# A change to a kernel

A Trainium2 kernel in raw Bass. Each change is traced through the code before it is run; then its result is given, and at the end why.

## The inputs

From the reference program:

~~~python
D_MODEL = 1024
BATCH = 1
SEQ = 256
DEPTH = 2
GDN_HEADS = 8
GDN_DK = 128
GDN_DV = 128
GDN_QK = GDN_HEADS * GDN_DK
GDN_WIDTH = GDN_HEADS * GDN_DV
GDN_CONV_CH = 2 * GDN_QK + GDN_WIDTH
CONV_WIDTH = 5
CHUNK = 64
DIFF_HEADS = 8
DIFF_DH = 64
DIFF_DV = 2 * DIFF_DH
DIFF_QK = DIFF_HEADS * 2 * DIFF_DH
DIFF_WIDTH = DIFF_HEADS * DIFF_DV
Q_BLOCK = 128
ROPE_THETA = 500000.0
ROPE_DIM = DIFF_DH // 4
EPS = 1e-6
_SEG = (GDN_QK, GDN_QK, GDN_WIDTH, 4 * GDN_HEADS, GDN_WIDTH,
        DIFF_QK, DIFF_QK, DIFF_WIDTH, DIFF_WIDTH, D_MODEL, D_MODEL)
N_IN = sum(_SEG)
SPLIT_IDX = tuple(sum(_SEG[:i + 1]) for i in range(len(_SEG) - 1))
DEPTH_2 = 1
MIX_WIDTH = D_MODEL
POOL_WIDTH = MIX_WIDTH // 2
POOL_WINDOWS = (2, 4, 8, 16)
N_POOL_GROUPS = len(POOL_WINDOWS)
POOL_GROUP_DIM = POOL_WIDTH // N_POOL_GROUPS
ATTN_WIDTH = MIX_WIDTH - POOL_WIDTH
HEAD_DIM = 64
N_ATTN_HEADS = ATTN_WIDTH // HEAD_DIM
DILATED_BRANCHES = ((128, 1), (512, 4), (2048, 16))
ATTN_BLOCK = 128
def setup_inputs(seed=0):
    out = dict(first_inputs(seed))
    for name, value in second_inputs(seed + 1).items():
        if name != "x":
            out[name + "_2"] = value
    return out
def setup_inputs(seed=0):
    import zlib
    import numpy as np
    out = dict(_drawn_inputs(seed))
    spreads = {}
    factors = {'diff_subln_w': 3.834,
     'b_router_2': 2.678,
     'b_gate_up_2': 8.0,
     'b_down_2': 8.0,
     'g_ple_2': 7.592}
    for name, (base, spread) in spreads.items():
        noise = np.random.default_rng([zlib.crc32(name.encode()), seed]).standard_normal(out[name].shape)
        drawn = base * np.exp(spread * noise) if base else spread * noise
        out[name] = __import__('jax').numpy.asarray(drawn.astype(out[name].dtype))
    for name, factor in factors.items():
        out[name] = (out[name] * factor).astype(out[name].dtype)
    return out
~~~

## The kernel

This version passes the check below. Parts that the changes do not touch are left out, as marked.

~~~python
import math
from contextlib import ExitStack
import numpy as np
import concourse.bass as bass
from concourse import mybir
F32 = mybir.dt.float32
I32 = mybir.dt.int32
ALU = mybir.AluOpType
ACT = mybir.ActivationFunctionType
AXX = mybir.AxisListType.X
P = 128
S = 256
NT = S // P
D = 1024
KC = D // P
DEPTH = 2
H = 8
PAIRS = 4
NB = 512
CH = 3 * D
CB = CH // P
TAPS = 5
# ... lines 23 to 28 left out
BASE = 16
LOW, TOP = 4, 3
EPS = 1e-6
NE = 32
# ... lines 33 to 40 left out
DIFF_SCALE = 64 ** -0.5
C_ID, C_TRI, C_STRICT, C_IOTA, C_LVL = 0, 128, 384, 512, 640
C_M16 = C_LVL + TOP * 2 * P
C_BLK = C_M16 + 2 * P
# ... lines 45 to 51 stand in the diff
    j = np.arange(P)[:, None]
# ... lines 53 to 93 left out
def block_kernel(nc, a, out):
    ctx = ExitStack()
    with ctx:
# ... lines 97 to 99 left out
        def s(name):
            if name not in sems:
                sems[name] = ctx.enter_context(nc.semaphore(name))
            return sems[name]
# ... lines 104 to 110 stand in the diff
        def await_once(eng, signal):
            for name, signals in ONCE.items():
                if signal in signals:
                    eng.wait_ge(s(name), signals.index(signal) + 1)
# ... lines 115 to 119 left out
            def do(self, ins):
                self.n += 1
                ins.then_inc(self.sem, 1)
            def fence(self, but=0):
                self.eng.wait_ge(self.sem, self.base + self.n - but)
            def link(self, ins):
                self.do(ins)
                self.fence()
# ... lines 128 to 140 left out
        hT = sb("hT", [P, KC, S])
        c_main = sb("c_main_sb", [P, C_N])
        ident = c_main[:, C_ID:C_ID + P]
# ... lines 144 to 153 left out
        ones = sb("ones", [P, P])
        vec = sb("vec", [P, V_N])
        conv_wT = sb("conv_wT", [P, DEPTH * TAPS * CB])
        small = sb("small", [P, 64])
# ... lines 158 to 163 stand in the diff
        sinb = sb("sinb", [P, NT, ROPE_HALF])
        wab = sb("wab", [P, DEPTH * KC * 4 * H])
        ab = sb("ab", [P, 4, NT, H])
# ... lines 167 to 174 left out
        rel = sb("rel", [33, H])
        pos_i = sb("pos_i", [P, NT], I32)
        scratch = nc.dram_tensor("bias_scratch", (H, P, NB), F32).ap()
        rows_scratch = nc.dram_tensor("rows_scratch", (2 * H * 4, P), F32).ap()
        region = sb("region", [P, 19552 + KC * NB])
        def view(at, n):
            return region[:, at:at + n]
        qb, kb, vb = (view(n * NT * D, NT * D).rearrange("p (t c) -> p t c", t=NT) for n in range(3))
# ... lines 183 to 189 left out
        mT = view(6144, KC * S).rearrange("p (k t) -> p k t", k=KC)
        W0 = 12384
        def wk(n, k=1):
            return view(W0 + int(n * NB), int(k * NB))
# ... lines 194 to 200 left out
        def qkv_unit(u):
            return conv_b[:, 2 * u:2 * u + 2, PAD:PAD + S]
# ... lines 203 to 216 left out
        Lc, Uc = (wk(10 + n).rearrange("p (d k c) -> p d k c", d=2, c=BASE) for n in range(2))
# ... lines 218 to 223 stand in the diff
        T, V = units(T_f), units(V_f)
# ... lines 225 to 232 left out
        mz, zc = wk(19), wk(20)
        mg = [wk(n) for n in (4, 5, 12, 13)]
        z2 = view(0, 4096).rearrange("p (s t c) -> p s t c", s=4, t=NT)
        xn2 = view(4096, 2048).rearrange("p (t c) -> p t c", t=NT)
# ... lines 237 to 239 left out
        count = view(11264, 512)
# ... lines 241 to 247 stand in the diff
        h2 = view(0, 2048).rearrange("p (t c) -> p t c", t=NT)
# ... lines 249 to 252 left out
        gm, uc, sg, ysb = (view(4608 + n * NB, NB) for n in range(4))
# ... lines 254 to 260 left out
        logits, m_gt, m_eq, msk, gates, pre0, pre1, ranks = (te(8128 + 64 * n) for n in range(8))
# ... lines 262 to 267 left out
        brow = view(9568, 32)
        b_down = view(9600, 1024)
        grow = view(6144, 1024)
        ptok = view(11648, 512).rearrange("p (t c) -> p t c", t=NT)
        pT = view(12160, 512).rearrange("p (k t) -> p k t", k=2)
        pl = [view(12672 + n * NB, NB) for n in range(4)]
        xn3 = view(14720, 2048).rearrange("p (t c) -> p t c", t=NT)
        grow_l = view(16768, 1024)
        pb = [ctx.enter_context(nc.psum_tensor(f"bank{n}", [P, NB], F32)) for n in range(8)]
        block = ctx.enter_context(nc.Block())
        LAYER_TILES, seen = [], [0] * SLOTS
        for pos in range(26):
# ... lines 280 to 300 left out
        def tile_read(l, pos):
# ... lines 302 to 307 left out
            if pos < 24:
# ... lines 309 to 315 stand in the diff
                sp.dma_start(dst, src, **kw).then_inc(s(name), 16)
# ... lines 317 to 324 stand in the diff
                load(wab[:, l * 256:(l + 1) * 256].rearrange("p (k n) -> p k n", k=KC),
                     a["w_in"][l, :, AB:AB + 4 * H].rearrange(lay, p=P), "const_in")
                for off, n, src in ((R_GDN, P, a["gdn_norm_w"][l:l + 1, :]), (R_SUB, P, a["diff_subln_w"][l:l + 1, :]),
# ... lines 328 to 330 left out
                    load(rows[:, l * R_N + off:l * R_N + off + n], src.broadcast_to([P, n]), "const_in")
# ... lines 332 to 337 stand in the diff
                load(dst, src, f"w_in_slot{slot}")
                read[slot] = reader
            for l in range(DEPTH):
                for pos in range(26):
                    slot = LAYER_TILES[pos][0]
                    load_tile(slot_w(slot), tile_src(l, pos).rearrange(lay, p=P), slot, tile_read(l, pos))
                    if pos == 4:
                        sp.wait_ge(s("gpT_sb"), l + 1)
                        load(rows_scratch, gpT, "rows_stored")
                        sp.wait_ge(s("rows_stored"), 16 * (l + 1))
# ... lines 348 to 355 stand in the diff
                          ("z2_ps", 2 * (n + 1)))
# ... lines 357 to 360 left out
            sp.wait_ge(s("x_added"), 4 * DEPTH)
# ... lines 362 to 371 stand in the diff
            def bias_rows_in(row):
# ... lines 373 to 415 left out
            sp.wait_ge(s("stored"), 16 * NT)
        @block.tensor
        def _(pe):
            def w_wait(l, pos):
# ... lines 420 to 431 stand in the diff
                for k in range(n_k):
                    mm = pe.matmul(dst, lhs(k), w(k), start=(k == 0), stop=(k == n_k - 1))
                return mm
            def blk(ap):
                return lambda t, k: ap[:, t, k * P:(k + 1) * P]
# ... lines 437 to 439 left out
            for l in range(DEPTH):
                last = pe.transpose(pb[1][:, l * P:l * P + TAPS * CB], wk(0)[0:TAPS * CB, (1 + l) * P:(2 + l) * P],
                                    ident[0:TAPS * CB, 0:TAPS * CB])
            last.then_inc(once("vec_ps"), 1)
# ... lines 444 to 451 stand in the diff
                mm.then_inc(s("ab_ps"), 1)
                for u in range(12):
                    if u % 2 == 0:
                        w = w_wait(l, u // 2)
                    if u >= 4:
                        pe.wait_ge(s("qkv_sb"), l * 12 + u - 3)
                    for b in range(2):
# ... lines 459 to 464 stand in the diff
                            g_d = ab[:, 2 + d, :, :].rearrange("p t h -> p (t h)")
# ... lines 466 to 649 left out
                for g in range(2):
# ... lines 651 to 655 left out
                    for kind in range(2):
                        w = w_wait(l, 18 + 4 * g + kind)
                        src = (yaT, ybT)[kind]
                        for t in range(NT):
                            if g == 1:
# ... lines 661 to 682 stand in the diff
                    slot = MIX_SLOTS[u // 2]
                    pe.wait_ge(s(f"w_in_slot{slot}"), 16 * LOADED[slot])
                if u >= 4:
                    pe.wait_ge(s("z2_sb_act" if t == 0 else "z2_sb_dve"), (u - 4) // 2 + 1)
# ... lines 687 to 738 left out
            mm.then_inc(once("boutT_ps"), 1)
            await_once(pe, "boutT")
            for u in range(4):
                t, slot = u // 2, MIX_SLOTS[4 + u % 2]
# ... lines 743 to 750 stand in the diff
            mm.then_inc(once("logits_ps"), 1)
            await_once(pe, "mask_sb")
# ... lines 753 to 776 left out
            def combine():
                for hf in range(2):
                    for t in range(NT):
                        mm = pe.matmul(pb[4 + 2 * t + hf][:, :], CT[hf * 64:(hf + 1) * 64, t, :], ysb[hf * 64:(hf + 1) * 64, :],
# ... lines 781 to 786 stand in the diff
            pe.wait_ge(s("rounds_known"), 1)
            rounds = pe.value_load(rounds_i[0:1, 0:1], min_val=1, max_val=ROUNDS)
            n_items = pe.snap(rounds * NE)
            with pe.Fori(0, n_items) as i:
# ... lines 791 to 822 left out
                for j in range(2):
# ... lines 824 to 828 left out
                                           start=(j == 0 and c == 0), stop=(j == 1 and c == 3))
# ... lines 830 to 844 stand in the diff
                for g in range(2):
                    if t == 0:
                        pe.wait_ge(s(f"w_in_slot{g}"), 16 * (LOADED[g] + 1 + n_items))
                    product(pb[2 * g + t][:, :], lambda k: hT[:, k, t * P:(t + 1) * P], lambda k: slot_w(g)[:, k, :]).then_inc(s("ple_ps"), 1)
# ... lines 849 to 851 left out
        def _(act):
            me = Steps(act, "act_steps")
            in_layer = Steps(act, "act_layer_steps")
            in_head = Steps(act, "act_head_steps")
            in_merge = Steps(act, "act_merge_steps")
            def copies16(n, scale):
                for j, kp in enumerate((0, 2)):
                    act.wait_ge(s("tr_ps"), 4 * n + kp + 1)
                    for kk in range(2):
                        k = 2 * kp + kk
                        dst, sc = scale(k)
                        last = act.activation(dst, pb[kp][:, kk * S:(kk + 1) * S], ACT.Copy, scale=sc)
                    last.then_inc(s("tr_act"), 1)
            def row_rstd(steps, junk, added=None):
                for t in range(NT):
                    if added:
                        act.wait_ge(s(added), 2 * (t + 1))
                    steps.do(act.activation(junk[:, t, :], x[:, t, :], ACT.Square, accum_out=ss[:, t:t + 1]))
                steps.fence()
                ss_rstd(steps)
# ... lines 872 to 889 left out
            for t in range(NT):
# ... lines 891 to 902 stand in the diff
                in_layer.do(act.activation(ab_t[:, 1], ab_t[:, 1], ACT.Ln, bias=one1))
                in_layer.do(act.activation(ab[:, 0:2], ab[:, 0:2], ACT.Exp, scale=-1.0))
                act.activation(ea[:, :, :], rows[:, l * R_N + R_ALOG:l * R_N + R_ALOG + 16].rearrange("p (d h) -> p d h", d=2),
                               ACT.Exp).then_inc(s("ab_exp"), 1)
# ... lines 907 to 916 left out
                def unit_rnorms(i):
# ... lines 918 to 920 left out
                    act.activation(qk_rn[i % 2], pb[6 + i % 2][:, :], ACT.Ln, bias=eps).then_inc(s("qk_ln"), 1)
                    act.wait_ge(s("qk_ln"), l * 8 + i + 1)
                    act.activation(qk_rn[i % 2], qk_rn[i % 2], ACT.Exp, scale=-0.5).then_inc(s("qk_rn"), 1)
                def decay_exp(n):
# ... lines 925 to 932 stand in the diff
# ... lines 933 to 936 left out
                act.activation(gend[:, :], gend[:, :], ACT.Exp).then_inc(s("gcum_sb"), 1)
                for n in range(4):
                    decay_exp(n)
# ... lines 940 to 946 stand in the diff
# ... lines 947 to 1036 left out
                def gate_exps(g, t):
# ... lines 1038 to 1044 left out
                    for m in range(2):
                        last = act.activation(mg[2 * t + m], mg[2 * t + m], ACT.Exp, scale=-1.0)
                    last.then_inc(s("merge_exp"), 1)
                gate_exps(0, 0)
                copies16(4 * l + 1, lambda k: (yaT[:, k, :], 1.0))
                copies16(4 * l + 2, lambda k: (ybT[:, k, :], 1.0))
                gate_exps(0, 1)
                for t in range(NT):
                    gate_exps(1, t)
                copies16(4 * l + 3, lambda k: (mT[:, k, :], 1.0))
                for t in range(NT):
# ... lines 1056 to 1076 stand in the diff
            await_once(act, "pmix_ps")
            for g in range(4):
                last = act.activation(mixT[:, g, :], pb[2 + g // 2][:, (g % 2) * S:(g % 2 + 1) * S], ACT.Copy,
                                      scale=vec[:, V_POOL + g:V_POOL + g + 1])
# ... lines 1081 to 1087 left out
            for i in range(PAIRS):
# ... lines 1089 to 1099 left out
                for m in range(2):
                    last = act.activation(aT2[:, 4 * m:4 * m + 4, :], units(pb[3 + m][:, :]), ACT.Copy)
                last.then_inc(s("at_pT"), 1)
# ... lines 1103 to 1110 stand in the diff
            last.then_inc(once("gate_exp"), 1)
            await_once(act, "gatesT_ps")
            act.activation(gatesT[0:NE, :], pb[2][0:NE, 0:2 * P], ACT.Copy).then_inc(once("gatesT"), 1)
# ... lines 1114 to 1124 left out
            with act.Fori(0, n_items) as i:
                act.wait_ge(s("g_clamped"), i + 1)
                act.activation(sg, gm, ACT.Sigmoid, scale=1.702).then_inc(s("sig"), 1)
                gathered(i + 2)
                turned(i + 2)
# ... lines 1130 to 1139 stand in the diff
                me.link(act.activation(rstd[:, t:t + 1], ss[:, t:t + 1], ACT.Ln, bias=eps, scale=1.0 / D))
                act.activation(rstd[:, t:t + 1], rstd[:, t:t + 1], ACT.Exp, scale=-0.5).then_inc(s("rstd"), 1)
            for u in range(4):
                act.wait_ge(s("ple_low"), u + 1)
# ... lines 1144 to 1150 left out
        def _(dve):
            me = Steps(dve, "dve_steps")
            in_layer = Steps(dve, "dve_layer_steps")
            in_conv = Steps(dve, "dve_conv_steps")
            in_diff = Steps(dve, "dve_diff_steps")
            in_dil = Steps(dve, "dve_dil_steps")
            in_moe = Steps(dve, "dve_moe_steps")
            def copies16(n, scale):
                for kp in (1, 3):
                    dve.wait_ge(s("tr_ps"), 4 * n + kp + 1)
                    for kk in range(2):
                        dst, sc = scale(2 * kp + kk)
# ... lines 1163 to 1176 stand in the diff
            me.fence()
            me.link(dve.memset(one1, 1.0))
            dve.wait_ge(s("const_in"), 16 * NCONST)
            me.link(dve.tensor_copy(cosb[:, :, 0:1], pos_i[:, :].unsqueeze(2)))
            dve.tensor_scalar(ones[:, 0:1], ones[:, 0:1], 1.0, None, ALU.mult).then_inc(once("ones_set"), 1)
# ... lines 1182 to 1196 left out
            dve.tensor_scalar(sinb[:, :, :], sinb[:, :, :], 1.0, None, ALU.mult).then_inc(once("angles"), 1)
# ... lines 1198 to 1204 left out
            dve.tensor_scalar(lam_s, lam_s, 1.0, None, ALU.mult).then_inc(once("lam_sums"), 1)
            await_once(dve, "lam_exp")
            lam2 = lam_s.rearrange("p (l a) -> p l a", a=2)
            me.link(dve.tensor_tensor(neg_lam.unsqueeze(2), lam2[:, :, 1:2], lam2[:, :, 0:1], ALU.subtract))
# ... lines 1209 to 1220 stand in the diff
                z = ab[:, 2:4]
# ... lines 1222 to 1228 left out
                in_layer.link(dve.tensor_tensor(ab_t[:, 0], ab_t[:, 0], ab_t[:, 1], ALU.add))
# ... lines 1230 to 1235 stand in the diff
                        dve.wait_ge(s("silu_sb"), l * 12 + u - 1)
                    for j in range(TAPS):
                        for m in range(2):
                            b = 2 * u + m
                            src, dst = conv_b[:, b, j:j + S], conv_o[u % 2][:, m * S:(m + 1) * S]
# ... lines 1241 to 1251 left out
                def silu_unit(u):
# ... lines 1253 to 1260 stand in the diff
                        dve.wait_ge(s("gcum_ps"), l + 1)
# ... lines 1262 to 1443 left out
                def z_clamp(n):
# ... lines 1445 to 1451 stand in the diff
                        ins = dve.tensor_tensor(conv_b[:, (m + 1) * H + n, PAD:PAD + S], mz[:, m * S:(m + 1) * S], zc[:, m * S:(m + 1) * S], ALU.mult)
# ... lines 1453 to 1497 left out
                def gate_clamp(g, t):
# ... lines 1499 to 1506 stand in the diff
                    for m in range(2):
                        in_layer.do(dve.tensor_tensor(mg[2 * t + m], mg[2 * t + m], pb[2 * m + t][:, :], ALU.mult))
                    in_layer.fence()
                    dve.tensor_tensor(qb[:, t, g * NB:(g + 1) * NB], mg[2 * t], mg[2 * t + 1], ALU.add).then_inc(s("merged"), 1)
# ... lines 1511 to 1516 left out
                for t in range(NT):
                    gate_clamp(1, t)
                for t in range(NT):
                    gate_merge(1, t)
                copies16(4 * l + 3, lambda k: (mT[:, k, :], None))
                for u in range(4):
                    dve.wait_ge(s("xo_ps"), 4 * l + u + 1)
                    xs = x[:, u // 2, (u % 2) * NB:(u % 2 + 1) * NB]
# ... lines 1525 to 1538 stand in the diff
                    dve.wait_ge(s("at_pT_ps"), n - 1)
# ... lines 1540 to 1566 left out
            for u in range(4):
                dve.wait_ge(s("xm_ps"), u + 1)
                xs = x[:, u // 2, (u % 2) * NB:(u % 2 + 1) * NB]
# ... lines 1570 to 1585 stand in the diff
            dve.tensor_scalar(rt[:, 0:2].unsqueeze(2), top8[:, :, 0:1], -1.0, None, ALU.mult).then_inc(once("top_neg"), 1)
# ... lines 1587 to 1593 left out
            for sh in (1, 2, 4, 8, 16):
                r2.do(dve.tensor_copy(dst[:, :, 0:sh], src[:, :, 0:sh]))
                r2.link(dve.tensor_tensor(dst[:, :, sh:NE], src[:, :, sh:NE], src[:, :, 0:NE - sh], ALU.add))
                src, dst = dst, (pre1 if dst is pre0 else pre0)
            for t in range(NT):
# ... lines 1599 to 1604 stand in the diff
            r2.link(dve.tensor_reduce(rt[:, 6:8], gates, AXX, ALU.add))
# ... lines 1606 to 1649 left out
            for u in range(4):
# ... lines 1651 to 1667 stand in the diff
                if u < 3:
# ... lines 1669 to 1714 left out
~~~

## The check

Each version is built for the chip and then run in the instruction-level simulator with its race detector on. The run must end, and the outputs must be finite and agree with the reference within bounds. A version can fail by a data race, a semaphore race, a deadlock, NaN or inf, wrong values, a read of memory that it has not written, or a refusal by the build. The simulator fills memory that was never written with NaN and refuses most reads of bytes that still belong to an earlier tile.

## Change 1, to the kernel above

~~~diff
--- before.py
+++ after.py
@@ -45,7 +45,7 @@
 C_ID16 = C_BLK + P
 C_MISC = C_ID16 + BASE
 C_N = C_MISC + 12
-V_NORM, V_MIX, V_FFN, V_PLE, V_POOL, V_N = 0, 16, 24, 32, 40, 44
+V_NORM, V_MIX, V_FFN, V_PLE, V_FIN, V_POOL, V_N = 0, 16, 24, 32, 40, 48, 52
 V_BANK = (0, 0, 1)
 GATE_BANKS = ((4, 6), (5, 7))
 def shape_constants():
@@ -104,7 +104,7 @@
         ONCE = {
             "pe_once": ("vec_ps", "pool_ps", "pmix_ps", "boutT_ps", "logits_ps", "rank_ps", "gatesT_ps", "pT_ps"),
             "act_once": ("sincos", "vec_sb", "lam_exp", "pooled", "pmixed", "boutT", "gate_exp", "gatesT", "pT_sb"),
-            "dve_once": ("ones_set", "angles", "lam_sums", "top_neg", "mask_sb", "gates_sb"),
+            "dve_once": ("ones_set", "angles", "lam_sums", "mix_gain", "top_neg", "mask_sb", "gates_sb"),
         }
         def once(signal):
             return next(s(name) for name, signals in ONCE.items() if signal in signals)
@@ -158,6 +158,7 @@
         eps, one1, ss, rstd = small[:, 0:1], small[:, 1:2], small[:, 4:6], small[:, 6:8]
         st_o, rs_o = small[:, 8:10], small[:, 10:12]
         mx, nmx, ssum, rsum = small[:, 12:16], small[:, 16:20], small[:, 20:24], small[:, 24:28]
+        rstd2, r12 = small[:, 38:40], small[:, 40:42]
         lam_s, neg_lam = small[:, 28:32], small[:, 32:34]
         st_d, rs_d = small[:, 34:36], small[:, 36:38]
         cosb = sb("cosb", [P, NT, ROPE_HALF])
@@ -218,6 +219,9 @@
         Bc = [wk(n).rearrange("p (d k c) -> p d k c", d=2, c=BASE) for n in (12, 20)]
         tc = wk(21).rearrange("p (d k c) -> p d k c", d=2, c=BASE)
         gp, gpT = wk(15)[:, 0:64], wk(15)[0:64, 64:64 + P]
+        rr_in, rr = wk(16, 0.5).rearrange("p (t c) -> p t c", t=NT), wk(16.5, 0.5)
+        bucket = wk(13)[0:33, :]
+        bias_at = [17, 18, 19, 20, 21, 10, 11, 12]
         Us_f = [wk(n) for n in range(2)]
         Us = [units(f) for f in Us_f]
         T_f, V_f = wk(2), wk(3)
@@ -241,7 +245,6 @@
         wpool = view(11776, 512).rearrange("p (g c) -> p g c", g=4)
         bout = view(12288, 1024)
         bias2 = view(13312, 4096)
-        bucket = view(17920, NB)[0:33, :]
         qkT2 = view(17920, 512)
         aT2 = units(view(18432, 1024))
         p2 = [view(4096 + n * 1024, 1024) for n in range(2)]
@@ -309,7 +312,7 @@
                 return "merge_ps1", l * 8 + pos - 15
             return "xo_ps", l * 4 + pos - 21
         lay = "(k p) n -> p k n"
-        NCONST = 7 + DEPTH * 7 + 2
+        NCONST = 8 + DEPTH * 7 + 2
         @block.sync
         def _(sp):
             def load(dst, src, name, **kw):
@@ -317,8 +320,9 @@
             load(c_main[:, :], a["c_main"], "const_in")
             load(x[:, :, :], a["x"][0].rearrange("(t p) c -> p t c", p=P), "const_in")
             load(wk(0)[V_NORM:V_MIX, 0:P], a["norm_w"].rearrange("l (k p) -> (l k) p", p=P), "const_in")
-            for row, name in ((V_MIX, "g_mix_2"), (V_FFN, "g_ffn_2"), (V_PLE, "g_ple_2")):
-                load(wk(0)[row:row + 8, 0:P], a[name].rearrange("l (k p) -> (l k) p", p=P), "const_in")
+            for row, name in ((V_MIX, "g_mix_2"), (V_FFN, "g_ffn_2"), (V_PLE, "g_ple_2"), (V_FIN, "final_norm_w")):
+                src = a[name] if name != "final_norm_w" else a[name].rearrange("(l n) -> l n", l=1)
+                load(wk(0)[row:row + 8, 0:P], src.rearrange("l (k p) -> (l k) p", p=P), "const_in")
             load(wk(0)[V_POOL:V_N, 0:P], a["pool_scale_2"].rearrange("l (k p) -> (l k) p", p=P), "const_in")
             for l in range(DEPTH):
                 load(wk(0)[0:TAPS * CB, (1 + l) * P:(2 + l) * P], a["conv_w"][l].rearrange("w (b p) -> (w b) p", p=P), "const_in")
@@ -332,6 +336,7 @@
             load(rel[0:32, :], a["rel_bias_2"], "const_in")
             load(pos_i[:, :], a["positions"][0].rearrange("(t p) -> p t", p=P), "const_in", allow_slow_non_contiguous=True)
             read = {}
+            load(bucket, a["c_bucket"], "bucket_in")
             def load_tile(dst, src, slot, reader):
                 if slot in read:
                     sp.wait_ge(s(read[slot][0]), read[slot][1])
@@ -348,8 +353,12 @@
                         for rows_of, dst, name in ((0, E_all, "g_rows_in"), (4 * H, LT_all, "b_rows_in")):
                             load(dst.rearrange("p h u c -> p (h u c)"),
                                  rows_scratch[rows_of:rows_of + 4 * H, :].rearrange("(o r) c -> o (r c)", o=1).broadcast_to([P, 4 * H * P]), name)
+                    if l == 0 and pos == 6:
+                        sp.wait_ge(s("bias_rows"), H)
+                        for h0, h1 in ((0, 5), (5, H)):
+                            load(scratch[h0:h1].rearrange("h p n -> p h n"),
+                                 wk(bias_at[h0], h1 - h0).rearrange("p (h n) -> p h n", n=NB), "bias_stored")
             sp.wait_ge(s("z_gated"), 8 * DEPTH)
-            load(bucket, a["c_bucket"], "bucket_in")
             load(grow_l, a["final_norm_w"].rearrange("(o n) -> o n", o=1).broadcast_to([P, D]), "fnorm_in")
             for n in range(4):
                 load_tile(slot_w(MIX_SLOTS[n]), a["w_in_2"][0, :, n * NB:(n + 1) * NB].rearrange(lay, p=P), MIX_SLOTS[n],
@@ -362,10 +371,8 @@
             load(band, a["c_band"].rearrange("(t p) (g c) -> p t g c", p=P, g=4), "mix_in")
             load(count.rearrange("p (t c) -> p t c", t=NT), a["c_count"].rearrange("(t p) c -> p t c", p=P), "mix_in")
             load(wpool, a["w_pool_2"][0].rearrange("g p c -> p g c"), "mix_in")
-            sp.wait_ge(s("bias_rows"), H)
-            load(scratch.rearrange("h p n -> p h n"), view(0, H * NB).rearrange("p (h n) -> p h n", h=H), "bias_stored")
-            sp.wait_ge(s("bias_stored"), 16)
-            sp.wait_ge(s("normed"), 2 * DEPTH + 2)
+            sp.wait_ge(s("bias_stored"), 32)
+            sp.wait_ge(s("x_final"), NT)
             for t in range(NT):
                 src = bass.AP(scratch.tensor, 255 - t * P, [[NB - 1, P], [P * NB, H], [1, S]])
                 load(bias2.rearrange("p (h t k) -> p h t k", h=H, t=NT)[:, :, t, :], src, "mix_in")
@@ -420,12 +427,15 @@
                 slot, k = LAYER_TILES[pos]
                 pe.wait_ge(s(f"w_in_slot{slot}"), 16 * (l * PER_LAYER[slot] + k + 1))
                 return slot_w(slot)
-            def transpose16(src, n):
-                for kp in range(4):
-                    for kk in range(2):
-                        for t in range(NT):
+            def transpose16(src, n, ready=None):
+                for t in range(NT):
+                    if ready:
+                        pe.wait_ge(s(ready[0]), ready[1] + t * ready[2])
+                    for kp in range(4):
+                        for kk in range(2):
                             last = pe.transpose(pb[kp][:, (2 * kk + t) * P:(2 * kk + t + 1) * P], src(t, 2 * kp + kk), ident)
-                    last.then_inc(s("tr_ps"), 1)
+                        if t == NT - 1:
+                            last.then_inc(s("tr_ps"), 1)
                 pe.wait_ge(s("tr_act"), 2 * (n + 1))
                 pe.wait_ge(s("tr_dve"), 2 * (n + 1))
             def product(dst, lhs, w, n_k=KC):
@@ -444,8 +454,7 @@
             await_once(pe, "vec_sb")
             for l in range(DEPTH):
                 hb = l * H
-                pe.wait_ge(s("normed"), 2 * (l + 1))
-                transpose16(blk(kb), 4 * l)
+                transpose16(blk(x), 4 * l, ("x_added", 4 * l - 2, 2) if l > 0 else None)
                 for t in range(NT):
                     mm = product(pb[6][:, t * 32:(t + 1) * 32], lambda k: hT[:, k, t * P:(t + 1) * P],
                                  lambda k: wab[:, l * 256 + k * 32:l * 256 + (k + 1) * 32])
@@ -459,6 +468,18 @@
                         c = (2 * (u % 2) + b) * P
                         mm = product(pb[u % 4][:, b * S:(b + 1) * S], lambda k: w[:, k, c:c + P], lambda k: hT[:, k, :])
                     mm.then_inc(s("qkv_ps"), 1)
+                    if u == 0:
+                        pe.wait_ge(s("rr_in"), NT * (l + 1))
+                        for t in range(NT):
+                            mm = pe.matmul(pb[4][:, t * P:(t + 1) * P], rr_in[:, t, :], ident, start=True, stop=True)
+                        mm.then_inc(s("rr_ps"), 1)
+                    elif l == 0 and u in (6, 7):
+                        pe.wait_ge(s("bucket_in"), 16)
+                        for h in range(4 * (u - 6), 4 * (u - 5)):
+                            if h >= 2:
+                                pe.wait_ge(s("bias_rows"), h - 1)
+                            pe.matmul(pb[(4, 7)[h % 2]][:, :], rel[:, h:h + 1].broadcast_to([33, P]), bucket,
+                                      start=True, stop=True).then_inc(s("bias_ps"), 1)
                     if u == 1:
                         pe.wait_ge(s("g_sb"), l + 1)
                         for d in range(2):
@@ -661,22 +682,12 @@
                                 pe.wait_ge(s("merged"), 4 * l + 1 + t)
                             product(pb[2 * kind + t][:, :], lambda k: src[:, k, t * P:(t + 1) * P],
                                     lambda k: w[:, k, :]).then_inc(s(f"merge_ps{t}"), 1)
-                pe.wait_ge(s("merged"), 4 * (l + 1))
-                transpose16(blk(qb), 4 * l + 3)
+                transpose16(blk(qb), 4 * l + 3, ("merged", 4 * l + 3, 1))
                 for u in range(4):
                     t, g = divmod(u, 2)
                     w = w_wait(l, 24 + g)
                     product(pb[4 + u][:, :], lambda k: mT[:, k, t * P:(t + 1) * P], lambda k: w[:, k, :]).then_inc(s("xo_ps"), 1)
-                pe.wait_ge(s("x_added"), 4 * (l + 1))
-            pe.wait_ge(s("bucket_in"), 16)
-            for h in range(H):
-                if h >= 4:
-                    pe.wait_ge(s("bias_rows"), h - 3)
-                pe.matmul(pb[4 + h % 4][:, :], rel[:, h:h + 1].broadcast_to([33, P]), bucket[0:33, :],
-                          start=True, stop=True).then_inc(s("bias_ps"), 1)
-            pe.wait_ge(s("normed"), 2 * DEPTH + 4)
-            transpose16(blk(xn2), 8)
-            pe.wait_ge(s("bias_rows"), H)
+            transpose16(blk(x), 8, ("x_added", 4 * DEPTH - 2, 2))
             for u in range(8):
                 t = u % 2
                 if t == 0:
@@ -743,8 +754,7 @@
                 if t == 0:
                     pe.wait_ge(s(f"w_in_slot{slot}"), 16 * LOADED[slot])
                 product(pb[4 + u][:, :], lambda k: mixT[:, k, t * P:(t + 1) * P], lambda k: slot_w(slot)[:, k, :]).then_inc(s("xm_ps"), 1)
-            pe.wait_ge(s("normed"), 2 * DEPTH + 6)
-            transpose16(blk(h2), 9)
+            transpose16(blk(x), 9, ("x_mixed", 2, 2))
             pe.wait_ge(s("ffn_in"), 16 * 3)
             for t in range(NT):
                 mm = product(pb[0][:, t * NE:(t + 1) * NE], lambda k: hT[:, k, t * P:(t + 1) * P], lambda k: wr[:, k, :])
@@ -781,6 +791,7 @@
                                        start=False, stop=False, skip_group_check=True)
                 mm.then_inc(s("combined"), 1)
             pe.wait_ge(s("onehot"), 1)
+            pe.wait_ge(s("h2_sb"), NT)
             gather()
             pe.wait_ge(s("X_sb"), 1)
             turn_gathered()
@@ -830,15 +841,13 @@
                     mm.then_inc(s("y_ps" if j == 1 else "w_used4"), 1)
             pe.wait_ge(s("y_sb"), n_items + 1)
             combine()
-            pe.wait_ge(s("x_moe"), 4)
             pe.wait_ge(s("ple_in"), 16 * 2)
             for t in range(NT):
                 for k in range(2):
-                    mm = pe.transpose(pb[4][:, k * S + t * P:k * S + (t + 1) * P], ptok[:, t, k * P:(k + 1) * P], ident)
+                    mm = pe.transpose(pb[3][:, k * S + t * P:k * S + (t + 1) * P], ptok[:, t, k * P:(k + 1) * P], ident)
             mm.then_inc(once("pT_ps"), 1)
-            pe.wait_ge(s("normed"), 2 * DEPTH + 8)
-            transpose16(blk(xn3), 10)
             await_once(pe, "pT_sb")
+            transpose16(blk(x), 10, ("x_moe", 2, 2))
             pe.wait_ge(s("w_in_slot2"), 16 * (LOADED[2] + 1 + n_items))
             wp = slot_mem(2)[:, 0:2048].rearrange("p (k n) -> p k n", k=2)
             for t in range(NT):
@@ -891,12 +900,14 @@
                 square_sum(t)
             for l in range(DEPTH):
                 hb = l * H
+                copies16(4 * l, lambda k: (hT[:, k, :], vec[:, l * KC + V_NORM + k:l * KC + V_NORM + k + 1]))
                 in_layer.fence()
                 ss_rstd(in_layer)
-                copies16(4 * l, lambda k: (hT[:, k, :], vec[:, l * KC + V_NORM + k:l * KC + V_NORM + k + 1]))
                 act.wait_ge(s("ab_ps"), l + 1)
+                act.wait_ge(s("rstd"), l + 1)
                 for t in range(NT):
-                    last = act.activation(ab[:, :, t, :], pb[6][:, t * 32:(t + 1) * 32].rearrange("p (c h) -> p c h", c=4), ACT.Copy)
+                    last = act.activation(ab[:, :, t, :], pb[6][:, t * 32:(t + 1) * 32].rearrange("p (c h) -> p c h", c=4),
+                                          ACT.Copy, scale=rstd[:, t:t + 1])
                 last.then_inc(s("ab_sb"), 1)
                 act.wait_ge(s("ab_neg"), l + 1)
                 in_layer.link(act.activation(ab_t[:, 1], ab_t[:, 1], ACT.Exp))
@@ -925,8 +936,10 @@
                     act.wait_ge(s("gd_diff"), hb + n + 1)
                     act.activation(E_all[:, n], E_all[:, n], ACT.Exp).then_inc(s("gd_ex"), 1)
                 for u in range(12):
-                    act.wait_ge(s("qkv_ps"), l * 12 + u + 1)
-                    act.activation(qkv_unit(u), pb[u % 4][:, :].rearrange("p (b c) -> p b c", b=2), ACT.Copy).then_inc(s("qkv_sb"), 1)
+                    if l == 0 and u in (7, 8):
+                        for h in range(4 * (u - 7), 4 * (u - 6)):
+                            act.wait_ge(s("bias_ps"), h + 1)
+                            act.activation(wk(bias_at[h]), pb[(4, 7)[h % 2]][:, :], ACT.Copy).then_inc(s("bias_rows"), 1)
                     if u > 0:
                         sigmoid_unit(u - 1)
                 unit_squares(0)
@@ -940,7 +953,8 @@
                 for u in range(12):
                     act.wait_ge(s("seg_ps"), l * 12 + u + 1)
                     dst = (qb, kb, vb)[u // 4]
-                    act.activation(dst[:, u % 2, (u // 2 % 2) * NB:(u // 2 % 2 + 1) * NB], pb[u % 4][:, :], ACT.Copy).then_inc(s("seg_sb"), 1)
+                    act.activation(dst[:, u % 2, (u // 2 % 2) * NB:(u // 2 % 2 + 1) * NB], pb[u % 4][:, :], ACT.Copy,
+                                   scale=rstd[:, u % 2:u % 2 + 1]).then_inc(s("seg_sb"), 1)
                     if u in (0, 1, 2, 4):
                         first = 6 if u == 4 else 2 * u
                         for i in (first, first + 1):
@@ -1056,21 +1070,22 @@
                     act.wait_ge(s("x_added"), 4 * l + 2 * (t + 1))
                     square_sum(t)
             me.start(0)
-            def bias_copies(hs):
-                for h in hs:
-                    act.wait_ge(s("bias_ps"), h + 1)
-                    act.activation(view(h * NB, NB), pb[4 + h % 4][:, :], ACT.Copy).then_inc(s("bias_rows"), 1)
+            await_once(act, "mix_gain")
+            copies16(8, lambda k: (hT[:, k, :], vec[:, V_MIX + k:V_MIX + k + 1]))
             in_layer.fence()
             ss_rstd(me)
-            bias_copies(range(4))
-            act.wait_ge(s("normed"), 2 * DEPTH + 2)
-            row_rstd(me, xn2)
-            bias_copies(range(4, H))
-            copies16(8, lambda k: (hT[:, k, :], vec[:, V_MIX + k:V_MIX + k + 1]))
-            act.wait_ge(s("bias_stored"), 16)
+            act.wait_ge(s("x_final"), NT)
+            for t in range(NT):
+                me.do(act.activation(xn2[:, t, :], x[:, t, :], ACT.Square, accum_out=ss[:, t:t + 1]))
+            me.fence()
+            me.link(act.activation(rstd2, ss, ACT.Ln, bias=eps, scale=1.0 / D))
+            me.link(act.activation(rstd2, rstd2, ACT.Exp, scale=-0.5))
+            for t in range(NT):
+                act.activation(r12[:, t:t + 1], rstd2[:, t:t + 1], ACT.Copy, scale=rstd[:, t:t + 1]).then_inc(s("r12"), 1)
+            act.wait_ge(s("r12"), NT)
             for u in range(0, 8, 2):
                 act.wait_ge(s("z2_ps"), u + 1)
-                act.activation(z2[:, u // 2, 0, :], pb[4 + u % 4][:, :], ACT.Copy).then_inc(s("z2_sb_act"), 1)
+                act.activation(z2[:, u // 2, 0, :], pb[4 + u % 4][:, :], ACT.Copy, scale=r12[:, 0:1]).then_inc(s("z2_sb_act"), 1)
             await_once(act, "pool_ps")
             act.activation(pooledT[:, 0:NB], pb[0][:, :], ACT.Copy)
             act.activation(pooledT[:, NB:2 * NB], pb[1][:, :], ACT.Copy).then_inc(once("pooled"), 1)
@@ -1103,8 +1118,8 @@
             await_once(act, "boutT_ps")
             act.activation(mixT[:, 4:6, :], pb[0][:, :].rearrange("p (k t) -> p k t", k=2), ACT.Copy)
             act.activation(mixT[:, 6:8, :], pb[1][:, :].rearrange("p (k t) -> p k t", k=2), ACT.Copy).then_inc(once("boutT"), 1)
+            copies16(9, lambda k: (hT[:, k, :], vec[:, V_FFN + k:V_FFN + k + 1]))
             row_rstd(me, h2, "x_mixed")
-            copies16(9, lambda k: (hT[:, k, :], 1.0))
             await_once(act, "top_neg")
             for t in range(NT):
                 last = act.activation(gates[:, t, :], logits[:, t, :], ACT.Exp, bias=rt[:, t:t + 1])
@@ -1130,10 +1145,10 @@
                 act.wait_ge(s("y_ps"), i + 1)
                 act.activation(ysb, pb[2][:, :], ACT.Copy).then_inc(s("y_sb"), 1)
             act.preload_act_table_set("natural_log_exp_and_others")
+            await_once(act, "pT_ps")
+            act.activation(pT, pb[3][:, :].rearrange("p (k t) -> p k t", k=2), ACT.Copy).then_inc(once("pT_sb"), 1)
+            copies16(10, lambda k: (hT[:, k, :], vec[:, V_PLE + k:V_PLE + k + 1]))
             row_rstd(me, xn3, "x_moe")
-            await_once(act, "pT_ps")
-            act.activation(pT, pb[4][:, :].rearrange("p (k t) -> p k t", k=2), ACT.Copy).then_inc(once("pT_sb"), 1)
-            copies16(10, lambda k: (hT[:, k, :], vec[:, V_PLE + k:V_PLE + k + 1]))
             def last_rstd(t):
                 act.wait_ge(s("x_ple"), 2 * (t + 1))
                 me.link(act.activation(xn3[:, t, :], x[:, t, :], ACT.Square, accum_out=ss[:, t:t + 1]))
@@ -1163,14 +1178,10 @@
                         src = pb[kp][:, kk * S:(kk + 1) * S]
                         last = dve.tensor_copy(dst, src) if sc is None else dve.tensor_scalar(dst, src, sc, None, ALU.mult)
                     last.then_inc(s("tr_dve"), 1)
-            def normed(dst, n, row=None):
-                dve.wait_ge(s("rstd"), n + 1)
+            def normed(dst, n, row, signal):
+                dve.wait_ge(s("rstd"), n)
                 for t in range(NT):
-                    if row is None:
-                        ins = dve.tensor_scalar(dst[:, t, :], x[:, t, :], rstd[:, t:t + 1], None, ALU.mult)
-                    else:
-                        ins = dve.scalar_tensor_tensor(dst[:, t, :], x[:, t, :], rstd[:, t:t + 1], row, ALU.mult, ALU.mult)
-                    ins.then_inc(s("normed"), 1)
+                    dve.scalar_tensor_tensor(dst[:, t, :], x[:, t, :], rstd[:, t:t + 1], row, ALU.mult, ALU.mult).then_inc(s(signal), 1)
             me.do(dve.memset(small[:, :], EPS))
             me.do(dve.memset(ones[:, :], 1.0))
             me.do(dve.memset(rel[32:33, :], 1.0))
@@ -1209,12 +1220,15 @@
             me.link(dve.tensor_tensor(neg_lam, neg_lam, lam_init, ALU.subtract))
             await_once(dve, "sincos")
             await_once(dve, "vec_sb")
+            dve.tensor_tensor(vec[:, V_MIX:V_MIX + KC], vec[:, V_MIX:V_MIX + KC], vec[:, V_FIN:V_FIN + KC], ALU.mult).then_inc(once("mix_gain"), 1)
             me.link(dve.memset(conv_b[:, :, 0:PAD], 0.0))
             me.link(dve.memset(conv_b[:, :, PAD + S:XC], 0.0))
             for l in range(DEPTH):
                 hb = l * H
-                normed(kb, l)
                 copies16(4 * l, lambda k: (hT[:, k, :], vec[:, l * KC + V_NORM + k:l * KC + V_NORM + k + 1]))
+                dve.wait_ge(s("rstd"), l + 1)
+                for t in range(NT):
+                    dve.tensor_scalar(rr_in[:, t, :], ones[:, :], rstd[:, t:t + 1], None, ALU.mult).then_inc(s("rr_in"), 1)
                 in_layer.do(dve.memset(conv_b[:, 0:H, 0:PAD], 0.0))
                 in_layer.do(dve.memset(conv_b[:, 0:H, PAD + S:XC], 0.0))
                 dve.wait_ge(s("ab_sb"), l + 1)
@@ -1230,6 +1244,10 @@
                 in_layer.do(dve.reciprocal(ab[:, 0:2], ab[:, 0:2]))
                 in_layer.link(dve.tensor_scalar(ab_t[:, 0], ab_t[:, 0], -1.0, None, ALU.mult))
                 dve.tensor_tensor(z, ab_t[:, 0], ea[:, :, :].unsqueeze(2).broadcast_to([P, 2, NT, H]), ALU.mult).then_inc(s("g_sb"), 1)
+                def scale_unit(u):
+                    dve.wait_ge(s("qkv_ps"), l * 12 + u + 1)
+                    dve.tensor_tensor(qkv_unit(u), pb[u % 4][:, :].rearrange("p (b c) -> p b c", b=2),
+                                      rr.unsqueeze(1).broadcast_to([P, 2, S]), ALU.mult).then_inc(s("qkv_sb"), 1)
                 def conv_unit(u):
                     dve.wait_ge(s("qkv_sb"), l * 12 + u + 1)
                     if u >= 2:
@@ -1253,8 +1271,13 @@
                     dve.wait_ge(s("sgm_sb"), l * 12 + u + 1)
                     dve.tensor_tensor(qkv_unit(u), conv_o[u % 2].rearrange("p (b c) -> p b c", b=2),
                                       sgm[u % 2].rearrange("p (b c) -> p b c", b=2), ALU.mult).then_inc(s("silu_sb"), 1)
+                dve.wait_ge(s("rr_ps"), l + 1)
+                in_layer.link(dve.tensor_copy(rr, pb[4][:, 0:S]))
+                scale_unit(0)
                 for u in range(12):
                     conv_unit(u)
+                    if u < 11:
+                        scale_unit(u + 1)
                     if u > 0:
                         silu_unit(u - 1)
                     if u == 2:
@@ -1445,7 +1468,7 @@
                     dve.wait_ge(s("z_ps"), hb + n + 1)
                     if hb + n > 0:
                         dve.wait_ge(s("z_sb"), hb + n)
-                    dve.tensor_scalar(zc, pb[3][:, :], -40.0, None, ALU.max).then_inc(s("z_low"), 1)
+                    dve.tensor_scalar(zc, pb[3][:, :], rstd[:, n % 2:n % 2 + 1], -40.0, ALU.mult, ALU.max).then_inc(s("z_low"), 1)
                 def z_silu(n):
                     dve.wait_ge(s("z_exp"), hb + n + 1)
                     for m in range(2):
@@ -1499,8 +1522,8 @@
                     dve.wait_ge(s(f"merge_ps{t}"), l * 8 + 4 * g + 2)
                     if g == 1:
                         dve.wait_ge(s("merged"), 4 * l + t + 1)
-                    dve.tensor_scalar(mg[2 * t], pb[GATE_BANKS[0][t]][:, :], -40.0, None, ALU.max)
-                    dve.tensor_scalar(mg[2 * t + 1], pb[GATE_BANKS[1][t]][:, :], -40.0, None, ALU.max).then_inc(s("gates_low"), 1)
+                    dve.tensor_scalar(mg[2 * t], pb[GATE_BANKS[0][t]][:, :], rstd[:, t:t + 1], -40.0, ALU.mult, ALU.max)
+                    dve.tensor_scalar(mg[2 * t + 1], pb[GATE_BANKS[1][t]][:, :], rstd[:, t:t + 1], -40.0, ALU.mult, ALU.max).then_inc(s("gates_low"), 1)
                 def gate_merge(g, t):
                     dve.wait_ge(s(f"merge_ps{t}"), l * 8 + 4 * g + 4)
                     dve.wait_ge(s("merge_exp"), 4 * l + 2 * g + t + 1)
@@ -1525,14 +1548,13 @@
                     dve.tensor_tensor(xs, xs, pb[4 + u][:, :], ALU.add).then_inc(s("x_added"), 1)
                 dve.wait_ge(s("x_added"), 4 * (l + 1))
             dve.wait_ge(s("fnorm_in"), 16)
-            normed(x, 2, grow_l)
-            dve.wait_ge(s("normed"), 2 * DEPTH + 2)
-            normed(xn2, 3)
+            await_once(dve, "mix_gain")
             copies16(8, lambda k: (hT[:, k, :], vec[:, V_MIX + k:V_MIX + k + 1]))
-            dve.wait_ge(s("bias_stored"), 16)
+            normed(x, DEPTH + 1, grow_l, "x_final")
+            dve.wait_ge(s("r12"), NT)
             for u in range(1, 8, 2):
                 dve.wait_ge(s("z2_ps"), u + 1)
-                dve.tensor_copy(z2[:, u // 2, 1, :], pb[4 + u % 4][:, :]).then_inc(s("z2_sb_dve"), 1)
+                dve.tensor_scalar(z2[:, u // 2, 1, :], pb[4 + u % 4][:, :], r12[:, 1:2], None, ALU.mult).then_inc(s("z2_sb_dve"), 1)
             def pair_bias(i):
                 n, p = DEPTH * H + i, p2[i % 2]
                 if i >= 2:
@@ -1570,16 +1592,16 @@
                 dve.tensor_tensor(xs, xs, pb[4 + u][:, :], ALU.add).then_inc(s("x_mixed"), 1)
             dve.wait_ge(s("x_mixed"), 4)
             dve.wait_ge(s("g_ffn_in"), 16)
-            normed(h2, 4, grow)
-            copies16(9, lambda k: (hT[:, k, :], None))
+            copies16(9, lambda k: (hT[:, k, :], vec[:, V_FFN + k:V_FFN + k + 1]))
             dve.memset(CT, 0.0)
-            dve.wait_ge(s("normed"), 2 * DEPTH + 6)
             dve.memset(ysb, 0.0).then_inc(s("y_sb"), 1)
             dve.wait_ge(s("ffn_in"), 16 * 3)
             r2 = Steps(dve, "dve_router_steps")
             await_once(dve, "logits_ps")
-            r2.link(dve.tensor_tensor(logits, pb[0][:, 0:2 * NE].rearrange("p (t e) -> p t e", t=NT),
-                                      brow.unsqueeze(1).broadcast_to([P, NT, NE]), ALU.add))
+            dve.wait_ge(s("rstd"), DEPTH + 2)
+            for t in range(NT):
+                r2.do(dve.scalar_tensor_tensor(logits[:, t, :], pb[0][:, t * NE:(t + 1) * NE], rstd[:, t:t + 1], brow, ALU.mult, ALU.add))
+            r2.fence()
             for t in range(NT):
                 r2.do(dve.max(top8[:, t, :], logits[:, t, :]))
             r2.fence()
@@ -1599,6 +1621,7 @@
                 r2.do(dve.scalar_tensor_tensor(msk[:, t, :], src[:, t, :], rt[:, 4 + t:5 + t], m_eq[:, t, :], ALU.is_le, ALU.mult))
             r2.fence()
             dve.tensor_tensor(msk, msk, m_gt, ALU.add).then_inc(once("mask_sb"), 1)
+            normed(h2, DEPTH + 2, grow, "h2_sb")
             await_once(dve, "mask_sb")
             await_once(dve, "gate_exp")
             r2.link(dve.tensor_tensor(gates, gates, msk, ALU.mult))
@@ -1651,17 +1674,18 @@
                 xs = x[:, u // 2, (u % 2) * NB:(u % 2 + 1) * NB]
                 dve.tensor_tensor(xs, xs, pb[4 + u][:, :], ALU.add).then_inc(s("x_moe"), 1)
             dve.wait_ge(s("x_moe"), 4)
-            normed(xn3, 5)
             copies16(10, lambda k: (hT[:, k, :], vec[:, V_PLE + k:V_PLE + k + 1]))
             r3 = Steps(dve, "dve_ple_steps")
             def gate_low(u):
                 dve.wait_ge(s("ple_ps"), 2 * u + 1)
-                dve.tensor_scalar(pl[u], pb[u // 2 + 2 * (u % 2)][:, :], -40.0, None, ALU.max).then_inc(s("ple_low"), 1)
+                t = u // 2
+                dve.tensor_scalar(pl[u], pb[t + 2 * (u % 2)][:, :], rstd[:, t:t + 1], -40.0, ALU.mult, ALU.max).then_inc(s("ple_low"), 1)
             def last_norm(t):
                 dve.wait_ge(s("x_ple"), 2 * (t + 1))
-                dve.wait_ge(s("rstd"), 7 + t)
+                dve.wait_ge(s("rstd"), DEPTH + 4 + t)
                 dve.scalar_tensor_tensor(x[:, t, :], x[:, t, :], rstd[:, t:t + 1], grow_l, ALU.mult, ALU.mult).then_inc(s("y_final"), 1)
             dve.wait_ge(s("ple_in"), 16 * 2)
+            dve.wait_ge(s("rstd"), DEPTH + 3)
             gate_low(0)
             for u in range(4):
                 t, g = divmod(u, 2)
~~~

### Trace

1. The hunks in order.
 - The vec layout gains `V_FIN` (rows 40:48), moving `V_POOL` to 48 and `V_N` to 52.
 - `dve_once` gains `mix_gain`. `small` gains `rstd2` 38:40 and `r12` 40:42.
 - `rr_in`, `rr`, `bucket` and `bias_at` are placed in wk 16, 16.5, 13 and 17..21, 10..12. The old `bucket` view goes.
 - `NCONST` rises by one, `final_norm_w` is loaded, and `bucket` loads early. The bias store moves to l=0, pos=6 as two DMAs.
 - `transpose16` puts t outermost and may wait per t. All callers in the diff except the merge now pass `x`.
 - PE adds `rr_ps` in bank 4 and the bias matmuls in banks 4 and 7 at u=6,7. It drops the `normed` waits, adds an `h2_sb` wait, and moves pT to bank 3.
 - ACT runs `copies16` before the rstd steps, scales its copies by rstd, and forms `r12`.
 - DVE replaces `normed` copies with `scale_unit`, scaled clamps and scaled logits. `normed(h2, ...)` moves behind `mask_sb`, while `dve.memset(ysb, 0.0)` stays.

2. Vec rows and constants. `final_norm_w` as one row of 1024 gives 8 rows, 40:48; the pool scale gives 4, 48:52. Const loads rise by exactly one, matching `8 + DEPTH * 7 + 2`, and bucket counts on `bucket_in`. The last wk view used, wk(21), ends at 12384 + 22*512 = 23648 = 19552 + 4096, the region's end. Closed.

3. `mix_gain` is fourth in `dve_once`. DVE issues ones_set, angles, lam_sums, mix_gain, then top_neg, in tuple order. ACT and DVE both await it before reading `V_MIX`. Closed.

4. Counts of `rstd`. Each `ss_rstd` adds one: layer 0 gives 1, layer 1 gives 2, after the layers 3. The second norm now uses `rstd2` and adds nothing; h2 gives 4, PLE 5, the last ones 6 and 7. The waits are l+1, `DEPTH + 1` = 3, `DEPTH + 2` = 4, `DEPTH + 3` = 5, `DEPTH + 4 + t` = 6, 7. They agree.

5. Could `transpose16` deadlock or overwrite a live bank? `tr_ps` gets four increments per call, at t=1, in kp order; consumers wait for 4n+kp+1. For l=1 the waits are `x_added` 2 and 4, and the last is x_added 6 and 8. Banks 0..3 were read by `gate_merge`, which precedes `merged`, and the mT transposes end on tr_act and tr_dve. The PLE call has n=10 and waits x_moe 2, 4. Closed.

6. Does `normed(x, ...)` overwrite x while PE transposes it? DVE runs `copies16(8, ...)` first, waiting for tr_ps 36, and the Trainium skill (TensorE page) says matmuls complete in program order. ACT's squares are behind rstd 3. Then `x_final` gates the second squares. Closed.

7. Algebra. `rr_in[p, c]` = rstd[p], and the product with ident puts rstd[n] at column n in every partition, which suits channel-major qkv. Clamps scale and then take max with -40. z2 carries `r12` = rstd * rstd2 and the gain is final times mix. All consistent.

8. Bias in layer 0. PE u=6 issues h=0..3; h=2 waits bias_rows 1. ACT at u=7 copies h=0..3 and waits bias_ps 1..4. PE u=7 then issues h=4..7 with waits 3..6, and ACT copies them at u=8. SP waits for 8 at pos 6, while PE up to u=8 needs only pos 4. No cycle. The banks of the u=1 cumulative matmuls are left out, so their meeting with banks 4 and 7 cannot be judged.

9. Who holds wk(10..12) and wk(20), wk(21) until the bias store has read them? `Lc`, `Uc`, `Bc`, `tc` are views of the same bytes and are used in the GDN part of the layer. The only remaining wait on `bias_stored` is `sp.wait_ge(s("bias_stored"), 32)`, after the layers; the ACT and DVE waits are removed. The later tile loads from SP follow the store in the queue, but the DMA page says completion is not FIFO per issuing engine. This is a possible race between the DMA's read and the later writes. Whether the later tile waits count as ordering it is not shown, and the writing lines are left out. It stays a risk.

10. The router part on DVE. The new order is:
 `dve.wait_ge(s("g_ffn_in"), 16)`, `copies16(9, ...)`, `dve.memset(CT, 0.0)`, `dve.memset(ysb, 0.0).then_inc(s("y_sb"), 1)`, logits, masks, and then `normed(h2, DEPTH + 2, grow, "h2_sb")`.
 Does `ysb` touch anything that `normed` still needs? `gm, uc, sg, ysb = (view(4608 + n * NB, NB) for n in range(4))` gives ysb = 4608 + 1536 = 6144 to 6656. `grow = view(6144, 1024)` is 6144 to 7168. The overlap is grow[:, 0:512].

11. The old order ran `normed(h2, 4, grow)` first and then `dve.wait_ge(s("normed"), 2 * DEPTH + 6)` before the memset of `ysb`. That wait protected grow and is removed. The gain has landed before the memset, since DVE waits `g_ffn_in` first, so the memset wins. No printed load refills grow between memset and `normed`.

12. Effect: for t=0 and t=1, h2[:, t, c] = x * rstd * grow[c], which is 0 for c in 0..511. PE waits `h2_sb` 2, then `gather()` feeds the experts with the tokens. Logits are unaffected, since they use hT with the `V_FFN` gain, so routing is right while every expert sees half its features as zero. The values stay finite and x_moe is wrong on every schedule. The many `r2` waits between memset and `normed` leave this deterministic, rather than a race on those bytes.

13. Remaining places. `gate_low` reads rstd[:, t] before x_ple reaches 2(t+1), and `last_rstd(t)` writes only column t. pT in bank 3 is copied by ACT before the transposes reuse it, through `await_once(pe, "pT_sb")`. Both close.

14. Weighing: the zeroed half of `grow` is certain on every schedule and gives finite wrong expert inputs. The unawaited bias store is possible and might be reported earlier as a race, but rests on lines left out. The forecast is wrong values.

Verdict before the run: it gives wrong values (chance of passing: 4 in 100).

### Result

The version failed with a data race.

~~~text
PsumBankConflict: PSUM bank conflict (core 0): DVE READ(bank1) and the earlier PE WRITE(bank1) both use PSUM bank 1, partitions 0-31, and nothing orders them: the earlier instruction is PE instruction #1118 and engine DVE is only synchronized with PE instructions through #1114.
Prior Instruction I-1762 :  PE Matmult out=[dt.float32@bank1_set+256:[[512, 128], [1, 128]]] in=[dt.float32@c_main_sb_set:[[1820, 128], [1, 128]], dt.float32@region_set+384:[[23648, 128], [1, 128]]] start_tensor_calc=True stop_tensor_calc=True is_transpose=True tile_size=(128, 128) tile_position=(0, 0) 
Current Instruction I-6425 : DVE TensorTensor wait:S[merge_exp]>=4 out=[dt.float32@region_set+18528:[[23648, 128], [1, 512]]] in=[dt.float32@region_set+18528:[[23648, 128], [1, 512]], dt.float32@bank1_set:[[512, 128], [1, 512]]] op=AluOpType.mult  update:S[dve_layer_steps]++1
~~~

## Trying a fix

The message sets a DVE read of bank 1, the `tensor_tensor` of `gate_merge` waiting for merge_exp 4, against PE transpose #1118; DVE is synchronized with PE only through #1114. In layer 0 that DVE instruction is `gate_merge(1, 1)`, which reads banks 1 and 3 through `pb[2 * m + t]`. The changed call passes `("merged", 4 * l + 3, 1)`, so PE starts t=0 after `gate_merge(1, 0)` alone, yet t=0 already writes all of banks 0..3. Step 5 took `merged` as covering both readers. The t=0 transposes need 4*l + 4, as before the change. The other per-t callers follow adds that read banks 4..7. The fault of steps 10 to 12 needs its own cure: zero `ysb` only after both `h2_sb` increments, which keeps the late `normed`.

~~~diff
--- before.py
+++ after.py
@@ -683,5 +683,5 @@
                             product(pb[2 * kind + t][:, :], lambda k: src[:, k, t * P:(t + 1) * P],
                                     lambda k: w[:, k, :]).then_inc(s(f"merge_ps{t}"), 1)
-                transpose16(blk(qb), 4 * l + 3, ("merged", 4 * l + 3, 1))
+                transpose16(blk(qb), 4 * l + 3, ("merged", 4 * l + 4, 0))
                 for u in range(4):
                     t, g = divmod(u, 2)
@@ -1595,5 +1595,4 @@
             copies16(9, lambda k: (hT[:, k, :], vec[:, V_FFN + k:V_FFN + k + 1]))
             dve.memset(CT, 0.0)
-            dve.memset(ysb, 0.0).then_inc(s("y_sb"), 1)
             dve.wait_ge(s("ffn_in"), 16 * 3)
             r2 = Steps(dve, "dve_router_steps")
@@ -1623,4 +1622,6 @@
             dve.tensor_tensor(msk, msk, m_gt, ALU.add).then_inc(once("mask_sb"), 1)
             normed(h2, DEPTH + 2, grow, "h2_sb")
+            dve.wait_ge(s("h2_sb"), NT)
+            dve.memset(ysb, 0.0).then_inc(s("y_sb"), 1)
             await_once(dve, "mask_sb")
             await_once(dve, "gate_exp")
~~~

With 4*l + 4 at both t, every DVE read of banks 0..3 is finished before a transpose writes them, and the count is reached without PE. The moved memset keeps its one `y_sb` increment and waits until `grow` has been read; `normed` waits only for `rstd`, so no cycle is seen. Risks lie in parts the first run never reached: pT in bank 3 after the expert loop, the bias reload, and views in left-out lines. A pass is somewhat more likely than not. Chance of passing: 66 in 100.

The patched version passed the check.

The run confirms that both edits together pass; neither was run alone, and the patched version was not run on a chip. The first edit cures the bank race. It gives up the early t=0 start of the merge transposes, the only part of the change taken back. Of the t=0 transposes, only those into banks 1 and 3 need `4 * l + 4`, since `gate_merge(1, 1)` reads no other bank; the patch also holds those into banks 0 and 2, as the wait before the change did. The count is not reached without PE, as the text before the run put it: `gate_merge` waits for `merge_ps0` and `merge_ps1`, but PE issues those products before this wait, so no cycle follows. The second keeps `normed(h2, ...)` behind `mask_sb`. The risks named for pT in bank 3, the bias reload and left-out views drew no objection.

## Why change 1 failed

Two engines on one PSUM bank need an order between them where they use the same quadrant of 32 partitions, whatever columns they touch. The message names a pair without that order, and before the change `pe.wait_ge(s("merged"), 4 * (l + 1))` gave it. For a chip, the Trainium skill's PSUM page says that a TensorE write and a VectorE read of one bank and quadrant at the same time raise a hardware error, and the read mostly gets wrong data; the transpose can also overwrite unread product columns. For `grow`, the rule is that a buffer may be zeroed only after its last reader has finished.

The trace in hindsight. Step 5 went wrong: "Banks 0..3 were read by `gate_merge`, which precedes `merged`". Each call adds one to `merged`, so setting `4 * l + 3` against the DVE order (0,0), (0,1), (1,0), (1,1) names the call still open. Step 5 counted the waits for x but never those for `merged`.

Steps 10 to 12 found a second fault that the code supports. It lies later than the race, so the first run stopped before reaching it, and its effect alone was not run. The patched version does not have it.

Step 14 therefore ranked wrongly: the earlier unordered pair is met first. The bias-store suspicion of step 9 drew no objection in the passing run; the lines that write those bytes are left out, so what orders them cannot be shown here.

To carry over. When one full wait before a block is split into smaller per-tile waits, list for each smaller value which producer or reader has not finished, and compare the banks (by quadrant) and the SBUF bytes it still uses with those that the early part touches. When a reader is moved later in the code, look for writes to its input, through any view of the same bytes, that it now follows.
